# A change to a kernel

A Trainium2 kernel in Tile. Each change is traced through the code before it is run; then its result is given, and at the end why.

## The inputs

From the reference program:

~~~python
D_MODEL = 1024
BATCH = 1
SEQ = 256
DEPTH = 1
MEM_LEN = 256
POOL_WINDOWS = (2, 4, 8, 16)
POOL_GROUPS = 4
POOL_GROUP_DIM = D_MODEL // 8
POOL_DIM = POOL_GROUPS * POOL_GROUP_DIM
MLA_HEADS = 8
QK_NOPE_DIM = 128
QK_ROPE_DIM = 64
V_HEAD_DIM = 128
Q_LORA_RANK = 384
KV_LORA_RANK = 256
MLA_V_DIM = MLA_HEADS * V_HEAD_DIM
ROPE_THETA = 10000.0
Q_BLOCK = 128
XATTN_HEADS = 4
XATTN_HEAD_DIM = 128
XATTN_DIM = XATTN_HEADS * XATTN_HEAD_DIM
N_BRANCHES = 3
IN_SPLIT_SIZES = (POOL_DIM, Q_LORA_RANK, KV_LORA_RANK, QK_ROPE_DIM, XATTN_DIM, N_BRANCHES * D_MODEL)
D_IN = sum(IN_SPLIT_SIZES)
N_GROUPS = 4
EXPERTS_PER_GROUP = 8
N_EXPERTS = N_GROUPS * EXPERTS_PER_GROUP
TOP_K = 2
D_EXPERT = D_MODEL // 4
MOE_BLOCK = 128
RMS_EPS = 1e-6
NEG_INF = -1e30
N_HEADS = 16
HEAD_DIM = D_MODEL // N_HEADS
N_MIXERS = 2
CHUNK = 64
LEFT_CHUNKS = 8
BAND = (LEFT_CHUNKS + 1) * CHUNK
REL_CLIP = 128
N_REL = (CHUNK - 1) + REL_CLIP + 1
N_A_LAYERS = (DEPTH + N_MIXERS - 1) // N_MIXERS
def setup_inputs(seed=0):
    out = dict(first_inputs(seed))
    for name, value in second_inputs(seed + 1).items():
        if name != "x":
            out[name + "_2"] = value
    return out
def setup_inputs(seed=0):
    import zlib
    import numpy as np
    out = dict(_drawn_inputs(seed))
    spreads = {}
    factors = {'gate_b': 3.337,
     'mem_norm_g': 2.777,
     'b_router_group': 8.0,
     'b_router_expert': 2.71,
     'g_post_mix_2': 3.501,
     'g_pre_ffn_2': 3.595,
     'g_post_ffn_2': 4.84}
    for name, (base, spread) in spreads.items():
        noise = np.random.default_rng([zlib.crc32(name.encode()), seed]).standard_normal(out[name].shape)
        drawn = base * np.exp(spread * noise) if base else spread * noise
        out[name] = __import__('jax').numpy.asarray(drawn.astype(out[name].dtype))
    for name, factor in factors.items():
        out[name] = (out[name] * factor).astype(out[name].dtype)
    return out
~~~

## The kernel

This version passes the check below. Parts that the changes do not touch are left out, as marked.

~~~python
import math
from collections import deque
from contextlib import ExitStack
import numpy as np
import concourse.bass as bass
import concourse.tile as tile
from concourse import mybir
from concourse.bass import ds
from concourse._compat import with_exitstack
F32 = mybir.dt.float32
F32R = mybir.dt.float32r
BF = mybir.dt.bfloat16
I32 = mybir.dt.int32
AF = mybir.ActivationFunctionType
OP = mybir.AluOpType
AX = mybir.AxisListType.X
EPS = 1e-6
NEG = -1.0e30
CAP = 32
C_ID, C_IOTA, C_IOT0, C_INVF, C_MASK, C_LST, C_END = 0, 128, 160, 192, 224, 352, 480
GAINS = [("mix_norm_g", 1024), ("q_norm_g", 384), ("kv_norm_g", 256), ("mem_norm_g", 1024),
         ("ffn_norm_g", 1024), ("final_norm_g", 1024), ("g_pre_mix_2", 1024), ("g_post_mix_2", 1024),
         ("g_pre_ffn_2", 1024), ("g_post_ffn_2", 1024), ("b_router_group", 4), ("b_router_expert", 32)]
G_OFF = {}
_o = 0
for _n, _w in GAINS:
    G_OFF[_n] = (_o, _w)
    _o += _w
G_LEN = _o
def _chunk_list():
    r = np.arange
    c = [("kv", "w_in", 0, 8, r(896, 1152)), ("q0", "w_in", 0, 8, r(512, 768)),
         ("q1", "w_in", 0, 8, np.concatenate([r(768, 896), r(1152, 1216)])),
         ("uk", "w_uk", 0, 2, r(1024)), ("uv", "w_uv", 0, 2, r(1024)),
         ("uqr", "w_uq", 0, 3, np.concatenate([h * 192 + 128 + r(64) for h in range(8)])),
         ("uqn0", "w_uq", 0, 3, np.concatenate([h * 192 + r(128) for h in range(0, 4)])),
         ("uqn1", "w_uq", 0, 3, np.concatenate([h * 192 + r(128) for h in range(4, 8)])),
         ("mk0", "w_mem_kv", 0, 8, r(0, 256)), ("mk1", "w_mem_kv", 0, 8, r(256, 512)),
         ("xq0", "w_in", 0, 8, r(1216, 1472)), ("xq1", "w_in", 0, 8, r(1472, 1728)),
         ("u0", "w_in", 0, 8, r(0, 256)), ("u1", "w_in", 0, 8, r(256, 512)),
         ("mv0", "w_mem_kv", 0, 8, r(512, 768)), ("mv1", "w_mem_kv", 0, 8, r(768, 1024))]
    def gate(i, j):
        return [(f"ga{i}_{j}", "w_in", 0, 8, 1728 + i * 1024 + j * 256 + r(256))]
    c += gate(0, 0)
    for i, (n, src, kt) in enumerate((("brp", "w_br_pool", 4), ("brm", "w_br_mla", 8), ("brx", "w_br_mem", 4))):
        for j in range(4):
            if i < 2 or j < 3:
                c += gate(i + (j == 3), (j + 1) % 4)
            c += [(f"{n}{j}", src, 0, kt, j * 256 + r(256))]
            if i == 2 and j:
                c += [(f"wo{j - 1}", "w_out", (j - 1) * 256, 2, r(1024))]
    c += [("wo3", "w_out", 768, 2, r(1024))]
    b1 = len(c)
    def qkv(n, g):
        return [(f"b{n}{g}", "w_qkv_2", 0, 8, "qkv".index(n) * 1024 + g * 256 + r(256))]
    for g in range(4):
        c += qkv("k", g) + qkv("q", g) + qkv("v", g)
    for g in range(4):
        c += [(f"bo{g}", "w_o_2", g * 256, 2, r(1024))]
    for i in range(12):
        if i < 11:
            c += [(f"fg{i}", "w_gate_2", 0, 8, i * 256 + r(256)), (f"fu{i}", "w_up_2", 0, 8, i * 256 + r(256))]
        if i:
            c += [(f"fd{i - 1}", "w_down_2", (i - 1) * 256, 2, r(1024))]
    return c, b1
CHUNKS, N_B1 = _chunk_list()
C_OFF, _o = {}, 0
for _c in CHUNKS:
    _n, _w = _c[0], _c[3] * len(_c[4])
    if _n[:3] not in ("brp", "brx"):
        C_OFF[_n] = (_o, _w, 0, 1)
        _o += 128 * _w
    elif int(_n[3]) % 2 == 0:
        for _i in range(2):
            C_OFF[_n[:3] + str(int(_n[3]) + _i)] = (_o, _w, _i, 2)
        _o += 256 * _w
C_LEN = _o
def _constants():
    c = np.zeros((128, C_END), np.float32)
    i = np.arange(128)
    c[:, C_ID:C_ID + 128] = np.eye(128)
    c[:, C_MASK:C_MASK + 128] = np.where(i[None, :] <= i[:, None], 0.0, NEG)
    c[:, C_LST:C_LST + 128] = i[:, None] < i[None, :]
    c[:, C_IOTA:C_IOTA + 32] = np.arange(1, 33)
    c[:, C_IOT0:C_IOT0 + 32] = np.arange(32)
    c[:, C_INVF:C_INVF + 32] = (1.0 / (10000.0 ** (np.arange(0, 64, 2) / 64.0))).astype(np.float32)
    s = np.arange(256)
    pool = np.zeros((128, 4, 384), np.float32)
    for g, w in enumerate((2, 4, 8, 16)):
        d = s[None, :] - s[:, None]
        a = np.where((d >= 0) & (d < w), 1.0 / np.minimum(s + 1, w)[None, :], 0.0) - (d == 0)
        pool[:, g, :256] = a[:128]
        pool[:, g, 256:] = a[128:, 128:]
    return c, pool.reshape(128, 1536)
def layout(I):
    f = lambda n: np.ascontiguousarray(np.asarray(I[n]))
    W = {n: f(n)[0] for n in ("w_in", "w_uq", "w_uk", "w_uv", "w_mem_kv", "w_br_pool", "w_br_mla", "w_br_mem", "w_out",
                              "w_qkv_2", "w_o_2", "w_gate_2", "w_up_2", "w_down_2")}
    wd = np.empty(C_LEN, np.float32)
    for name, src, k0, kt, cols in CHUNKS:
        o, n, i, m = C_OFF[name]
        a = W[src][k0:k0 + kt * 128][:, cols].reshape(kt, 128, len(cols)).transpose(1, 0, 2)
        wd[o:o + 128 * n * m].reshape(128, m, n)[:, i] = a.reshape(128, n)
    turned = lambda n: np.ascontiguousarray(f(n)[0].reshape(256, 8, 128).transpose(2, 1, 0).reshape(128, 2048))
    c, pool = _constants()
    gb = f("gate_b")[0].reshape(3, 8, 128).transpose(2, 0, 1).reshape(128, 24)
    psc = f("pool_scale")[0].reshape(4, 128).T
    gmx, gme = (f(n)[0].reshape(8, 128).T for n in ("mix_norm_g", "mem_norm_g"))
    q, k = np.arange(128)[:, None], np.arange(128)[None, :]
    rb = f("rel_bias_2")[0]
    diag = rb[:, np.clip(q - k, -63, 128) + 63]
    diag = np.where((q < 64) & (k >= 64), np.float32(NEG), diag)
    off = rb[:, np.clip(q + 128 - k, -63, 128) + 63]
    bias = np.stack([off, diag], axis=2)
    return {
        "x": f("x")[0], "xT": turned("x"), "memT": turned("mem"),
        "pos": np.ascontiguousarray(f("positions")[0].reshape(2, 128).T),
        "wd": wd, "cst": c, "cpool": pool,
        "vecs": np.ascontiguousarray(np.concatenate([gb, psc, gmx, gme], axis=1)),
        "gains": np.concatenate([f(n).reshape(-1) for n, _ in GAINS]),
        "poolw": np.ascontiguousarray(f("pool_w")[0].transpose(1, 0, 2).reshape(128, 512)),
        "wr": np.ascontiguousarray(np.concatenate([f("w_router_group")[0], f("w_router_expert")[0]], axis=1).reshape(128, 288)),
        "bias": np.ascontiguousarray(bias.transpose(1, 0, 2, 3).reshape(128, 4096)),
        "weg": f("w_gate_e")[0], "weu": f("w_up_e")[0], "wed": f("w_down_e")[0],
    }
def body(ctx, tc, I, out, dbg=None, until=None, cfg=None):
    nc = tc.nc
    cfg = dict(dict(ia=0, ip=3, iw=(1, 3), io=2, s8=23, s4=2, s2=3, x1=2, s1=5, sm=16, la=2, la1=4, la2=2, la4=3, e2=2, e4=2, e5=4, laq=1, lq=(0, 1), lak=2, lav=2, warm=14, la3=(4, 5), dm=(17, 16, 12), d0=6, d1=3, d2=13, d3=14, at3=(1,0), db=14, d4=5, wide=2,
                    slow={"fg0", "fu0", "uqn1"}, native=set() | {f"eu{2 * i + 1}" for i in range(16)}), **(cfg or {}))
    dbg = dbg or {}
    SB = ctx.enter_context(tc.tile_pool(name="sb", bufs=1))
    PS = ctx.enter_context(tc.tile_pool(name="ps", bufs=8, space=bass.MemoryType.PSUM))
    ctx.enter_context(tc.manual_schedule())
    cnt = [0]
    def nm(s):
        cnt[0] += 1
        return f"{s}_{cnt[0]}"
    def slots(tag):
        def new(shape, dt=F32, name=tag):
            return SB.tile(shape, dt, tag=tag, bufs=cfg[tag], name=nm(name))
        return new
    s8, s4, s2, s1, sm = (slots(t) for t in ("s8", "s4", "s2", "s1", "sm"))
    def keep(shape, dt=F32, name="k"):
        n = nm(name)
        return SB.tile(shape, dt, tag=n, bufs=1, name=n)
    def bank(shape, dt=F32, name="ps"):
        return PS.tile(shape, dt, tag="ps", bufs=8, name=nm(name))
    def dump(name, t):
        if name in dbg:
            nc.gpsimd.dma_start(dbg[name], t)
    act, dve, pe, pool = nc.scalar, nc.vector, nc.tensor, nc.gpsimd
    def copy(eng, o, i):
        if eng is act:
            act.activation(o, i, AF.Copy)
        else:
            dve.tensor_copy(o, i)
    def split(hi, lo, src):
        act.activation(hi, src, AF.Copy)
        dve.tensor_sub(lo, src, hi.bitcast(F32))
    LAST = {f"ed{e}": None for e in range(28, 32)}
    bias = {}
    def load_bias(g, eng):
        bias[g] = s4([128, 4, 256], name="bias")
        eng.dma_start(bias[g].rearrange("p h k -> p (h k)"), I["bias"][:, 1024 * g:1024 * g + 1024])
    BY_K = {"kv", "q0", "q1", "mv0", "mv1", "u0", "u1", "bv0", "bv1", "bv2", "bv3", "fg0", "fu0"}
    class Stream:
        def __init__(self, items):
            self.items, self.raw, self.parts = items, {}, {}
            self.units, self.first = [], []
            for c, (n, ap, shape) in enumerate(items):
                self.first.append(len(self.units))
                whole = n[0] == "e" or n in cfg["native"] or int(np.prod(shape[1:])) <= 1024
                self.units += [(c, h, 1 if whole else 2) for h in range(1 if whole else 2)]
            self.nl = self.nu = self.i = 0
            self.depth, self.la, self.later = cfg["d0"], cfg["la"], None
        def load(self, pieces=1):
            n, ap, shape = self.items[self.nl]
            if self.nl in self.raw:
                self.nl += 1
                return
            t = s8([128, 2048], name="raw")
            w = ap.shape[1] // pieces
            if n in LAST:
                LAST[n] = [(v.rearrange("p (j n) -> p j n", j=2)) for v in (t, ap)]
                parts = [(n, 0, 512)] + [(m, c, 256) for c in (512, 768) for m in LAST if n == "ed31"]
                for m, c, w in parts:
                    o, i = LAST[m]
                    nc.sync.dma_start(o[:, :, c:c + w], i[:, :, c:c + w])
            else:
                for i in range(pieces):
                    nc.sync.dma_start(t[:, i * w:i * w + w], ap[:, i * w:i * w + w])
            self.raw[self.nl] = t
            if C_OFF.get(n, (0, 0, 0, 1))[3] == 2:
                self.raw[self.nl + 2] = t[:, w // 2:w]
            self.nl += 1
            if n in ("bq0", "bv0"):
                load_bias(int(n == "bv0"), nc.sync)
        def conv(self):
            c, h, nh = self.units[self.nu]
            n, ap, shape = self.items[c]
            if self.nl <= c:
                self.load()
            kt, w = shape[1], int(np.prod(shape[1:]))
            src = self.raw[c][:, :w].rearrange("p (k n) -> p k n", k=kt)
            if nh == 2:
                if n in BY_K:
                    src = src[:, h * kt // 2:(h + 1) * kt // 2]
                else:
                    src = src[:, :, h * (w // kt) // 2:(h + 1) * (w // kt) // 2]
            if n[0] == "e" or n in cfg["native"]:
                self.parts[self.nu] = (src,)
            else:
                kt, nw = src.shape[1:]
                t = s8([128, 2, 1024], F32R, name="hilo")
                hi, lo = (t[:, i, :kt * nw].rearrange("p (k n) -> p k n", k=kt) for i in range(2))
                act.activation(hi, src, AF.Copy)
                slow = n in cfg["slow"]
                if slow:
                    second = lambda: pool.tensor_tensor(out=lo, in0=src, in1=hi.bitcast(F32), op=OP.subtract)
                else:
                    second = lambda: dve.tensor_sub(lo, src, hi.bitcast(F32))
                if self.later is None or slow:
                    second()
                else:
                    self.later.append(second)
                self.parts[self.nu] = hi, lo
            if h == nh - 1:
                self.raw.pop(c)
            self.nu += 1
            while self.nl < min(c + 1 + self.depth, len(self.items)):
                self.load()
        def upto(self, n):
            while self.nu < min(n, len(self.units)):
                self.conv()
        def early(self, n):
            self.later = later = []
            self.upto(self.first[self.i + n])
            self.later = None
            return lambda: [f() for f in later]
        def halves(self, name):
            assert self.items[self.i][0] == name, (self.items[self.i][0], name)
            u = self.first[self.i]
            for h in range(self.units[u][2]):
                self.upto(u + h + 1 + self.la)
                yield self.parts.pop(u + h)
            self.i += 1
        def next(self, name):
            assert self.items[self.i][0] == name, (self.items[self.i][0], name)
            u = self.first[self.i]
            n = self.units[u][2]
            self.upto(u + n + self.la)
            self.i += 1
            return [self.parts.pop(u + h) for h in range(n)]
    def dense(cs):
        r = []
        for n, _, _, kt, cols in cs:
            o, w, i, m = C_OFF[n]
            r.append((n, I["wd"][o:o + 128 * w * m].rearrange("(p n) -> p n", p=128), (128, kt, len(cols))))
        return r
    def expert(n, e):
        j = 2 if n == "wed" else 8
        return [(f"e{n[2]}{e}", I[n][e].rearrange("(p j) f -> p (j f)", j=j), (128, j, 2048 // j))]
    items = dense(CHUNKS[:N_B1])
    for q in range(8):
        for n in ("weg", "weu", "wed"):
            for e in range(4 * q, 4 * q + 4):
                items += expert(n, e)
    items += dense(CHUNKS[N_B1:])
    W = Stream(items)
    def wide_row(name, t, eng):
        o, w = G_OFF[name]
        eng.dma_start(t, bass.AP(tensor=I["gains"].tensor, offset=I["gains"].offset + o, ap=[[0, 128], [1, w]]))
    def gain(name, eng=pool, t=None):
        t = s4([128, G_OFF[name][1]], name="g") if t is None else t
        wide_row(name, t, eng)
        return t
    def rsqrt(m, r=None):
        n = m.shape[-1]
        t, y = sm([128, n]), sm([128, n])
        r = sm([128, n]) if r is None else r
        dve.tensor_scalar(r.bitcast(I32), m.bitcast(I32), -0.5, 0x5F3759DF, op0=OP.mult, op1=OP.add)
        dve.tensor_mul(t, r, r)
        dve.tensor_mul(y, t, m)
        dve.scalar_tensor_tensor(y, y, -10.0 / 3, y, op0=OP.add, op1=OP.mult)
        dve.scalar_tensor_tensor(r, y, 5.0, r, op0=OP.add, op1=OP.mult)
        dve.tensor_mul(t, r, r)
        dve.scalar_tensor_tensor(t, t, -27.0 / 1024, m, op0=OP.mult, op1=OP.mult)
        dve.scalar_tensor_tensor(r, t, 0.5625, r, op0=OP.add, op1=OP.mult)
        return r
    def rstd(ss, d):
        m = sm([128, ss.shape[-1]])
        dve.tensor_scalar(m, ss, 1.0 / d, EPS, op0=OP.mult, op1=OP.add)
        return rsqrt(m)
    def square_sum(src, acc):
        w = src.shape[-1]
        j = s2([128, 1024], BF, name="junk")
        act.activation(j[:, :w], src, AF.Square, accum_out=acc)
    def transposed(src, tt, b, hi, lo, whole=None):
        take_turned(turn(src, b), tt, b, hi, lo, whole)
    def turn(src, b):
        p = bank([128, 4, 128])
        for k in range(4):
            pe.transpose(p[:, k], src[:, (4 * b + k) * 128:(4 * b + k + 1) * 128], ident)
        return p
    def take_turned(p, tt, b, hi, lo, whole=None):
        o = [t[:, 4 * b:4 * b + 4, tt * 128:tt * 128 + 128] for t in (hi, lo, whole) if t is not None]
        if whole is not None:
            copy(act, o[2], p)
            p = o[2]
        split(o[0], o[1], p)
    def pieces(w, n0, n, kt):
        if w[0][0].shape[1] == kt:
            width = w[0][0].shape[2]
            c = slice(n0 % width, n0 % width + n)
            return [tuple(t[:, :, c] for t in w[n0 // width]) + (0,)]
        return [tuple(t[:, :, n0:n0 + n] for t in p) + (i * p[0].shape[1],) for i, p in enumerate(w)]
    def mm_tok(o, x, w, tt, n0=0, first=True, last=True, part="hl"):
        kt = x[0].shape[1]
        xs = slice(tt * 128, tt * 128 + 128)
        ps = pieces(w, n0, o.shape[-1], kt)
        if "h" in part:
            for hi, lo, k0 in ps:
                for k in range(hi.shape[1]):
                    pe.matmul(o, x[0][:, k0 + k, xs], hi[:, k], start=first and k0 + k == 0, stop=False)
                    pe.matmul(o, x[1][:, k0 + k, xs], hi[:, k], start=False, stop=False)
        if "l" in part:
            for hi, lo, k0 in ps:
                for k in range(hi.shape[1]):
                    pe.matmul(o, x[0][:, k0 + k, xs], lo[:, k], start=False, stop=last and k0 + k == kt - 1)
    def mm_col(o, x, w, b):
        kt = x[0].shape[1]
        (hi, lo, _), = pieces(w, b * 128, 128, kt)
        for k in range(kt):
            pe.matmul(o, hi[:, k], x[0][:, k], start=k == 0, stop=False)
            pe.matmul(o, hi[:, k], x[1][:, k], start=False, stop=False)
        for k in range(kt):
            pe.matmul(o, lo[:, k], x[0][:, k], start=False, stop=k == kt - 1)
    def col_chunk(name, x):
        p = bank([128, 2, 256])
        b = 0
        for w in W.halves(name):
            for i in range(w[0].shape[2] // 128):
                mm_col(p[:, b], x, [w], i)
                b += 1
        return p
    def tok_chunk(name, x):
        w = W.next(name)
        p = bank([128, 2, w[0][0].shape[2]])
        for tt in range(2):
            mm_tok(p[:, tt], x, w, tt)
        return p
    def accumulators():
        return [[bank([128, 512], name="acc") for _ in range(2)] for _ in range(2)]
    def k_part(w, acc, x, tt, first, last):
        for n in range(2):
            mm_tok(acc[tt][n], x, w, tt, n * 512, first, last)
    def k_chunk(name, acc, x, first, last):
        for n, w in enumerate(W.halves(name)):
            for tt in range(2):
                mm_tok(acc[tt][n], x, [w], tt, 0, first, last)
    cst, tri = keep([128, C_MASK], name="cst"), s1([128, 2, 128], name="tri")
    vecs = keep([128, 44], name="vecs")
# ... lines 363 to 372 left out
    for tt in range(2):
# ... lines 374 to 389 left out
    def row_factors(r, eng=act):
        p = bank([128, 256])
        for tt in range(2):
            pe.matmul(p[:, tt * 128:tt * 128 + 128], r[:, tt:tt + 1].to_broadcast([128, 128]), ident, start=True, stop=True)
        t = s1([128, 256], name="rows")
        copy(eng, t, p)
        return t
# ... lines 397 to 405 left out
    hT = s8([128, 8, 256], F32R, name="hT"), s8([128, 8, 256], F32R, name="hT")
    W.la = 0
    def x_parts(k0):
        for k in range(k0, k0 + 4):
            g = vecs[:, 28 + k:29 + k]
            act.activation(hT[0][:, k], xr[:, k], AF.Copy, scale=g)
            dve.scalar_tensor_tensor(hT[1][:, k], xr[:, k], g, hT[0][:, k].bitcast(F32), op0=OP.mult, op1=OP.subtract)
    x_parts(0)
    w = W.next("kv")
    x_parts(4)
    for i, (hi, lo) in enumerate(w):
# ... lines 417 to 427 left out
    MAGIC, PI = 12582912.0, 3.1415925
    for tt in range(2):
# ... lines 430 to 450 left out
    ssl, ssq = sm([128, 2]), sm([128, 2, 2])
    w = W.next("q0")
    for tt in range(2):
        square_sum(X[:, tt], ss[:, tt:tt + 1])
    for tt in range(2):
        square_sum(p_kv[tt], ssl[:, tt:tt + 1])
    dve.tensor_scalar(mx, ss, 1.0 / 1024, EPS, op0=OP.mult, op1=OP.add)
    W.la = cfg["la"]
    def latent_rstd(ss, d):
        dve.tensor_scalar(ss, ss, 1.0 / d, None, op0=OP.mult)
        dve.scalar_tensor_tensor(ss, mx, EPS, ss, op0=OP.mult, op1=OP.add)
        return rsqrt(ss)
    rl = latent_rstd(ssl, 256)
    ckv, cq = s2([128, 2, 256], name="ckv"), s4([128, 2, 384], name="cq")
    for tt in range(2):
# ... lines 466 to 468 left out
        for tt in range(2):
# ... lines 470 to 473 left out
    def latent(src, k0, kn, dst):
        p = bank([128, 2, 256])
        for k in range(kn):
            for tt in range(2):
                pe.transpose(p[:, k, tt * 128:tt * 128 + 128], src[:, tt, (k0 + k) * 128:(k0 + k + 1) * 128], ident)
        split(dst[0][:, k0:k0 + kn], dst[1][:, k0:k0 + kn], p[:, :kn])
    W.la = cfg["laq"]
    w = W.next("q1")
    p_q1 = [bank([128, 192]) for _ in range(2)]
    for part in "hl":
        for tt in range(2):
            mm_tok(p_q1[tt], hT, w, tt, part=part)
        if part == "h":
            latent(ckv, 0, 2, ckvT)
            W.upto(W.first[W.i] + 4)
            W.la = cfg["lak"]
    for tt in range(2):
        square_sum(p_q0[tt], ssq[:, 0, tt:tt + 1])
# ... lines 492 to 494 left out
    for tt in range(2):
# ... lines 496 to 499 left out
    knT = s8([128, 8, 256], name="knT")
    w = W.next("uk")
    for b in range(4):
        p = bank([128, 2, 256])
# ... lines 504 to 506 left out
    V = s8([128, 2, 1024], name="v")
    W.la = cfg["lav"]
    w = W.next("uv")
    W.la = cfg["la1"]
    for tt in range(2):
        for n in range(2):
# ... lines 513 to 515 left out
            if (tt, n) == cfg["lq"]:
                for k0, kn in ((0, 2), (2, 1)):
                    latent(cq, k0, kn, cqT)
                W.upto(W.first[W.i] + 4)
    rx_rows = row_factors(rx)
    hb = keep([128, 24], name="hb")
    act.activation(hb, vecs[:, :24], AF.Copy, scale=0.5)
    KVM = s8([128, 2, 1024], name="kvm")
    kmT = KVM[:, 0].rearrange("p (a b) -> p a b", a=4)
    VM = KVM[:, 1].rearrange("p (a b) -> p a b", a=2)
    def memk(i, p):
        dve.tensor_mul(kmT[:, 2 * i:2 * i + 2], p, rm_rows[:, None, :].to_broadcast([128, 2, 256]))
    def memv(i):
        p = tok_chunk(f"mv{i}", memT)
        for tt in range(2):
            act.activation(VM[:, tt, 256 * i:256 * i + 256], p[:, tt], AF.Copy, scale=rm[:, tt:tt + 1])
    def rope(o, src, tt, nh):
        t = s2([128, 8, 64], name="rt")[:, :nh]
        dve.tensor_mul(o, src, cc[:, tt, None, :].to_broadcast([128, nh, 64]))
        dve.tensor_mul(t[:, :, 0:32], src[:, :, 32:64], sn[:, tt, None, 0:32].to_broadcast([128, nh, 32]))
        dve.tensor_mul(t[:, :, 32:64], src[:, :, 0:32], sn[:, tt, None, 32:64].to_broadcast([128, nh, 32]))
        dve.tensor_add(o, o, t)
# ... lines 538 to 553 left out
    for tt in range(2):
# ... lines 555 to 557 left out
    QR = s8([128, 2, 1024], name="qr")
    qr = QR[:, 0].rearrange("p (a b c) -> p a b c", a=2, b=8)
    qrT = QR[:, 1].rearrange("p (a b) -> p a b", a=4)
    w = W.next("uqr")
    for tt in range(2):
        p = bank([128, 8, 64])
# ... lines 564 to 571 left out
    W.depth = cfg["d1"]
    qnT = s8([128, 8, 256], name="qnT")
    def uqn(g):
        w = W.next(f"uqn{g}")
        for b in range(2):
            p = bank([128, 2, 256])
            for i in range(2):
                mm_col(p[:, i], cqT, w, 2 * b + i)
            copy(act, qnT[:, 4 * g + 2 * b:4 * g + 2 * b + 2], p)
# ... lines 581 to 584 left out
    for tt in range(2):
# ... lines 586 to 601 left out
    def soft_max(s, nh, scale, src=None):
        src = s if src is None else src
        mx, nx, su, rc = sm([128, 4]), sm([128, 4]), sm([128, 4]), sm([128, 4])
        dve.tensor_reduce(mx[:, :nh], src, axis=AX, op=OP.max)
        dve.tensor_scalar(nx[:, :nh], mx[:, :nh], -scale, None, op0=OP.mult)
        for h in range(nh):
            act.activation(s[:, h], src[:, h], AF.Exp, bias=nx[:, h:h + 1], scale=scale, accum_out=su[:, h:h + 1])
        return s, nh, su, rc
    def soft_div(s, nh, su, rc):
        dve.reciprocal(rc[:, :nh], su[:, :nh])
        for h in range(nh):
            dve.tensor_scalar(s[:, h], s[:, h], rc[:, h:h + 1], None, op0=OP.mult)
    class Heads:
        def __init__(self, g, pairs, score, mask_fn, scale, value, take):
            self.g, self.pairs, self.score, self.mask_fn = g, pairs, score, mask_fn
            self.scale, self.value, self.take = scale, value, take
            self.at = {h: (i, j) for i, hs in enumerate(pairs) for j, h in enumerate(hs)}
        def scores(self):
            self.p1 = [bank([128, 2, 256]) for _ in self.pairs]
            self.p0 = [bank([128, 2, 128]) for _ in self.pairs]
            for p, qt, n in ((self.p1, 1, 256), (self.p0, 0, 128)):
                for j in range(2):
                    for i, hs in enumerate(self.pairs):
                        self.score(p[i][:, j], 4 * self.g + hs[j], qt, n)
            t = s8([128, 3, 512], name="s")
            self.s1 = [t[:, i].rearrange("p (a b) -> p a b", a=2) for i in range(2)]
            self.s0 = t[:, 2].rearrange("p (a b) -> p a b", a=4)
        def soft(self):
            self.st = []
            for i in range(2):
                self.mask_fn(self.s1[i], self.p1[i], [4 * self.g + h for h in self.pairs[i]], 1)
                self.st.append(soft_max(self.s1[i], 2, self.scale))
            for k, hs in enumerate(self.pairs):
                self.mask_fn(self.s0[:, 2 * k:2 * k + 2], self.p0[k], [4 * self.g + h for h in hs], 0)
            self.st.append(soft_max(self.s0, 4, self.scale))
        def div(self):
            for st in self.st:
                soft_div(*st)
        def turn(self):
            self.pt = s8([128, 4, 384], name="pT")
            for h in range(4):
                b, j = self.at[h]
                pt = bank([128, 384])
                pe.transpose(pt[:, 128:256], self.s1[b][:, j, 0:128], ident)
                pe.transpose(pt[:, 256:384], self.s1[b][:, j, 128:256], ident)
                pe.transpose(pt[:, 0:128], self.s0[:, 2 * b + j], ident)
                copy(act if h % 2 else dve, self.pt[:, h], pt)
        def outputs(self):
            for i in range(2):
                po = bank([128, 2, 256])
                for h in (2 * i, 2 * i + 1):
                    self.value(po, 4 * self.g + h, self.pt[:, h])
                self.take(2 * self.g + i, po)
    def score_mla(o, h, qt, n):
        qs = slice(qt * 128, qt * 128 + 128)
        pe.matmul(o, qnT[:, h, qs], knT[:, h, 0:n], start=True, stop=False)
        pe.matmul(o, qrT[:, h // 2, qs], krT[:, h % 2, 0:n], start=False, stop=True)
    def mask_mla(s, p, hs, qt):
        if qt:
            copy(act, s[:, :, 0:128], p[:, :, 0:128])
        k = slice(128 * qt, 128 * qt + 128)
        dve.tensor_add(s[:, :, k], p[:, :, k], mask[:, None, :].to_broadcast([128, 2, 128]))
    def value_mla(po, h, pt):
        o = po[:, h % 2]
        vs = slice(h * 128, h * 128 + 128)
        pe.matmul(o, V[:, 0, vs], pt[:, 0:256], start=True, stop=False)
        pe.matmul(o[:, 128:256], V[:, 1, vs], pt[:, 256:384], start=False, stop=True)
    def take_mla(i, po):
        split(yT["mla"][0][:, 2 * i:2 * i + 2], yT["mla"][1][:, 2 * i:2 * i + 2], po)
    yT = {"mla": tuple(s8([128, 8, 256], F32R, name="mla") for _ in range(2))}
    XU = s8([128, 2, 1024], name="xu")
    xqT = XU[:, 0].rearrange("p (a b) -> p a b", a=4)
    u = XU[:, 1].rearrange("p (a b) -> p a b", a=2)
    def xq(i):
        dve.tensor_mul(xqT[:, 2 * i:2 * i + 2], col_chunk(f"xq{i}", hT), rx_rows[:, None, :].to_broadcast([128, 2, 256]))
    def up(i):
        p = tok_chunk(f"u{i}", hT)
        for tt in range(2):
            act.activation(u[:, tt, 256 * i:256 * i + 256], p[:, tt], AF.Copy, scale=rx[:, tt:tt + 1])
    gate = {}
    def gates(i, j):
        p = col_chunk(f"ga{i}_{j}", hT)
        gate[i, j] = t = s2([128, 2, 256], name="gate")
        dve.tensor_mul(t, p, rx_rows[:, None, :].to_broadcast([128, 2, 256]))
        for b in range(2):
            c = i * 8 + 2 * j + b
            act.activation(t[:, b], t[:, b], AF.Tanh, bias=hb[:, c:c + 1], scale=0.5)
    merged, mh = [], {}
    def branch(i, j):
        if not merged:
            merged.append(s8([128, 8, 256], name="merged"))
        m, g = merged[0][:, 2 * j:2 * j + 2], gate.pop((i, j))
        p = col_chunk("br" + "pmx"[i] + str(j), yT[("pool", "mla", "mem")[i]])
# ... lines 695 to 704 left out
    A = [Heads(g, ((0, 1), (2, 3)), score_mla, mask_mla, 192 ** -0.5, value_mla, take_mla) for g in range(2)]
# ... lines 706 to 708 left out
    xq(1)
    A[0].div()
    up(0)
    A[0].turn()
# ... lines 713 to 731 left out
    memv(1)
    A[1].div()
    gates(0, 0)
    A[1].turn()
    sx = s8([128, 4, 2, 256], name="sx")
    st = []
    for i in range(2):
        for qt in range(2):
            p = bank([128, 2, 256])
            for h in range(2):
                pe.matmul(p[:, h], xqT[:, 2 * i + h, qt * 128:qt * 128 + 128], kmT[:, 2 * i + h], start=True, stop=True)
            st.append(soft_max(sx[:, 2 * i + qt], 2, 128 ** -0.5, p))
    for b in range(2):
        p = bank([128, 2, 256])
# ... lines 746 to 760 left out
    for h in range(4):
# ... lines 762 to 765 left out
        copy(act if h % 2 else dve, tx[:, h], p)
    W.depth, W.la = cfg["d2"], cfg["la2"]
    gates(0, 2)
    for i in range(2):
# ... lines 770 to 786 left out
    BIG = 3.0e38
    L = keep([128, 2, 40], name="L")
# ... lines 789 to 793 left out
    for i in range(3):
        for j in range(4):
            if (i, j) == cfg["at3"]:
                W.depth = cfg["d3"]
            if i or j:
                if j < 3 and (i, j) > (0, 1):
                    gates(i, j + 1)
# ... lines 801 to 812 left out
    H = s8([128, 2, 1024], name="h2")
    ssx = sm([128, 2, 2])
    XG = [s4([128, 8, 128], name="xg") for _ in range(2)]
# ... lines 816 to 818 left out
    def seed(tt, n):
        acc2.append(bank([128, 512], name="acc"))
        pe.matmul(acc2[-1], ident, X1[:, tt, n * 512:n * 512 + 512], start=True, stop=False)
    def x1(tt, n):
        s = slice(n * 512, n * 512 + 512)
        dve.tensor_add(X1[:, tt, s], X1[:, tt, s], acc[tt][n])
        square_sum(X1[:, tt, s], ssx[:, tt, n:n + 1])
    def turn_x1(tt, b):
        p = bank([128, 4, 128])
        for k in range(4):
            pe.transpose(p[:, k], xj[tt][:, 4 * b + k], ident)
        return p
    w, h = W.next("wo3"), mh.pop(3)
    k_part(w, acc, h, 0, False, True)
    mm_tok(acc[1][0], h, w, 1, 0, False, True)
# ... lines 834 to 851 left out
    for tt in range(2):
# ... lines 853 to 857 left out
    for tt in range(2):
        act.activation(H[:, tt], X1[:, tt], AF.Copy, scale=r[:, tt:tt + 1])
    for tt in range(2):
# ... lines 861 to 866 left out
    for tt in range(2):
        dve.max(mg[:, tt], L[:, tt, 0:8])
    dve.tensor_copy(rpg[:, :, 0:1], mg[:, :, 0:1])
    for tt in range(2):
        dve.match_replace(eg[:, tt], rpg[:, tt], L[:, tt, 0:8], BIG)
    dve.tensor_scalar(pen, eg[:, :, 0:4], 0.5 * BIG, NEG, op0=OP.is_lt, op1=OP.mult)
    for tt in range(2):
        dve.tensor_add(em[:, tt].rearrange("p (g e) -> p g e", g=4), L[:, tt, 8:40].rearrange("p (g e) -> p g e", g=4),
                       pen[:, tt, :, None].to_broadcast([128, 4, 8]))
    for tt in range(2):
        dve.max(me[:, tt], em[:, tt])
    dve.tensor_copy(rpe[:, :, 0:2], me[:, :, 0:2])
    for tt in range(2):
        dve.match_replace(er[:, tt], rpe[:, tt], em[:, tt], BIG)
    M = keep([128, 2, 32], BF, name="M")
# ... lines 882 to 892 left out
    OH = {}
    def onehot(q):
        t = s1([128, 2, 4, 32], name="oh")
        for tt in range(2):
            dve.tensor_tensor(out=t[:, tt], in0=rk[:, tt, 4 * q:4 * q + 4, None].to_broadcast([128, 4, 32]),
                              in1=iota1[:, None, :].to_broadcast([128, 4, 32]), op=OP.is_equal)
        OH[q] = t
    onehot(0)
    def gather(q):
        hj = [H[:, tt].rearrange("p (q j) -> p j q", j=8) for tt in range(2)]
        for b in range(2):
            p = bank([128, 4, 128], name="gat")
            for k in range(4):
                for tt in range(2):
                    pe.matmul(p[:, k], hj[tt][:, 4 * b + k], OH[q][:, tt].rearrange("p e s -> p (e s)"), start=tt == 0, stop=tt == 1)
            if b:
                dve.tensor_mul(XG[q % 2][:, 4:8], p, gcol[:, 4:8, None].to_broadcast([128, 4, 128]))
            else:
                for k in range(4):
                    act.activation(XG[q % 2][:, k], p[:, k], AF.Copy, scale=gcol[:, k:k + 1])
# ... lines 913 to 917 left out
    for tt in range(2):
# ... lines 919 to 925 left out
    for tt in range(2):
# ... lines 927 to 937 left out
        for tt in range(2):
# ... lines 939 to 964 left out
    def guard():
        rv = nc.values_load(mosti[0:1, 0:1], min_val=0, max_val=256)
        with tc.If(rv > CAP):
            overflow()
    W.la, W.depth = 0, cfg["dm"][0]
    W.upto(W.first[W.i] + 1)
    gather(0)
    PT, G = {}, {}
    def combine_weights(q):
        p = bank([128, 256], name="ptp")
        o = OH.pop(q)
        for tt in range(2):
            t = s1([128, 4, 32], name="ohw")
            pool.tensor_tensor(out=t, in0=o[:, tt], in1=Wt[:, tt, 4 * q:4 * q + 4, None].to_broadcast([128, 4, 32]),
                               op=OP.mult)
            pe.transpose(p[:, tt * 128:tt * 128 + 128], t.rearrange("p e s -> p (e s)"), ident)
        PT[q] = s1([128, 256], name="pt")
        copy(act, PT[q], p)
    def gate_up(q, n, width):
        if n == "g":
            G[q] = bank([128, 2, 256], name="gu")
        for e0 in range(0, 4, width):
            w = {e: W.next(f"e{n}{4 * q + e}")[0][0] for e in range(e0, e0 + width)}
            for k in range(8):
                for e in w:
                    s = slice(32 * e, 32 * e + 32)
                    pe.matmul(G[q][s, int(n == "u")], XG[q % 2][:, k, s], w[e][:, k], start=k == 0, stop=k == 7)
    def act_mul(q):
        g = G.pop(q)
        sl, a = s1([128, 256], name="silu"), s1([128, 2, 128], name="act")
        act.activation(sl, g[:, 0], AF.Silu)
        dve.tensor_mul(a, sl.rearrange("p (q j) -> p j q", j=2), g[:, 1].rearrange("p (q j) -> p j q", j=2))
        return a
    def act_T(q, a):
        t = bank([128, 2, 128], name="aT")
        for j in range(2):
            pe.transpose(t[:, j], a[:, j], ident)
        G[q] = s1([128, 2, 128], name="at")
        copy(act, G[q], t)
    def down(q, w, y, c=0, n=512):
        for j in range(2):
            for e in w:
                s = slice(32 * e, 32 * e + 32)
                pe.matmul(y[s, :n], G[q][:, j, s], w[e][:, j, c:c + n], start=j == 0, stop=j == 1)
    def take_down(q, y, eng, c=0, n=512):
        copy(eng, Y[:, q % 2, c:c + n], y[:, :n])
    def combine(q, c=0, n=512, tts=(0, 1)):
        for tt in tts:
            pe.matmul(acc[tt][c // 512][:, c % 512:c % 512 + n], PT[q][:, tt * 128:tt * 128 + 128], Y[:, q % 2, c:c + n],
                      start=False, stop=q == 7 and (c + n) % 512 == 0)
    for q in range(8):
        W.depth = cfg["dm"][min(q, len(cfg["dm"]) - 1)]
        width = 4 if q < cfg["wide"] else 2
        gate_up(q, "g", width)
        if q < 7:
            onehot(q + 1)
        if q == 0:
            guard()
        combine_weights(q)
        gate_up(q, "u", width)
        if q == 5:
            GG = s8([128, 2, 1024], name="gg")
            g_fp, g_fin = GG[:, 0], GG[:, 1]
            for t, n in ((g_fp, "g_pre_mix_2"), (g_fin, "final_norm_g")):
                pool.dma_start(t[0:1], I["gains"][None, G_OFF[n][0]:G_OFF[n][0] + 1024])
        if q == 7:
            W.depth = cfg["d4"]
        a = act_mul(q)
        if q:
            combine(q - 1)
        act_T(q, a)
        if q == 6:
            for n in (512, 0):
                s = slice(n, n + 512)
                p = [bank([128, 512]) for _ in range(2)]
                for i in range(2):
                    pe.matmul(p[i], ident[0:1, 0:1].to_broadcast([1, 128]), GG[0:1, i, s], start=True, stop=True)
                act.activation(g_fin[:, s], p[1], AF.Copy)
                dve.tensor_mul(g_fp[:, s], p[0], g_fin[:, s])
        if q < 7:
            gather(q + 1)
        if q:
            combine(q - 1, 512)
        else:
            Y = s8([128, 2, 1024], name="Y")
        y = [bank([128, 512], name="y") for _ in range(2)]
        if q == 7:
            width = 4
        for e0 in range(0, 4, width):
            w = {e: W.next(f"ed{4 * q + e}")[0][0] for e in range(e0, e0 + width)}
            down(q, w, y[0])
            if q < 7:
                down(q, w, y[1], 512)
        take_down(q, y[0], act)
        if q < 7:
            take_down(q, y[1], dve, 512)
    XF, XP = s8([128, 2, 1024], name="x2g"), s8([128, 2, 1024], name="x2gg")
    sa, sb = sm([128, 2, 2]), sm([128, 2, 2])
    hT = s8([128, 8, 256], F32R, name="hT"), s8([128, 8, 256], F32R, name="hT")
    def xp(tt, n):
        s = slice(n * 512, n * 512 + 512)
        dve.tensor_mul(XP[:, tt, s], acc[tt][n], g_fp[:, s])
    combine(7)
    for tt in range(2):
        xp(tt, 0)
        square_sum(acc[tt][0], sa[:, tt, 0:1])
    down(7, w, y[1], 512, 256)
    take_down(7, y[1], dve, 512, 256)
    pt = [turn(XP[:, 0], 0)]
    y = bank([128, 256], name="y")
    down(7, w, y, 768, 256)
    take_down(7, y, dve, 768, 256)
    pt.append(turn(XP[:, 1], 0))
    hl = [[t[:, 4 * b:4 * b + 4, tt * 128:tt * 128 + 128] for t in hT] for b in range(2) for tt in range(2)]
    for tt in range(2):
        act.activation(hl[tt][0], pt[tt], AF.Copy)
    second_k = W.early(1)
    combine(7, 512, 256)
    for tt in range(2):
        combine(7, 768, 256, (tt,))
        xp(tt, 1)
    pt += [turn(XP[:, tt], 1) for tt in range(2)]
    for tt in range(2):
        dve.tensor_sub(hl[tt][1], pt[tt], hl[tt][0].bitcast(F32))
    for i in range(2, 4):
        split(*hl[i], pt[i])
    for tt in range(2):
        square_sum(acc[tt][1], sa[:, tt, 1:2])
    if "x2" in dbg:
        for tt in range(2):
            for n in range(2):
                t = s2([128, 512], name="dbg")
                copy(act, t, acc[tt][n])
                nc.gpsimd.dma_start(dbg["x2"][:, tt, n * 512:n * 512 + 512], t)
    if until == "x2":
        return
    second_k()
    W.la = cfg["la4"]
    second = W.early(cfg["e2"])
    second()
    for tt in range(2):
        for n in range(2):
            s = slice(n * 512, n * 512 + 512)
            dve.tensor_mul(XF[:, tt, s], acc[tt][n], g_fin[:, s])
            square_sum(XF[:, tt, s], sb[:, tt, n:n + 1])
    def factors_2():
        s, m = sm([128, 2, 2]), sm([128, 2, 2])
        dve.tensor_add(s[:, 0], sa[:, :, 0], sa[:, :, 1])
        dve.tensor_add(s[:, 1], sb[:, :, 0], sb[:, :, 1])
        dve.tensor_scalar(m[:, 0], s[:, 0], 1.0 / 1024, EPS, op0=OP.mult, op1=OP.add)
        dve.tensor_scalar(m[:, 1], s[:, 1], 1.0 / 1024, None, op0=OP.mult)
        dve.scalar_tensor_tensor(m[:, 1], m[:, 0], EPS, m[:, 1], op0=OP.mult, op1=OP.add)
        r = rsqrt(m.rearrange("p a b -> p (a b)"), keep([128, 4], name="r2"))
        r8 = keep([128, 2], name="r8")
        dve.tensor_scalar(r8, r[:, 2:4], 0.125, None, op0=OP.mult)
        return r[:, 0:2], r[:, 2:4], r8
    oT = s8([128, 8, 256], F32R, name="oT"), s8([128, 8, 256], F32R, name="oT")
    KQV = {}
    def proj(n, g):
        if n == "k":
            KQV[g] = s8([128, 3, 2, 256], name="kqv")
        return tok_chunk(f"bv{g}", hT) if n == "v" else col_chunk(f"b{n}{g}", hT)
    def take(n, g, p):
        o = KQV[g][:, "kqv".index(n)]
        if n == "k":
            dve.tensor_mul(o, p, r12_rows[:, None, :].to_broadcast([128, 2, 256]))
        elif n == "q":
            copy(act, o, p)
        else:
            for tt in range(2):
                act.activation(o[:, tt], p[:, tt], AF.Copy, scale=r12[:, tt:tt + 1])
    def score_2(o, h, qt, n):
        b = 64 * (h % 2)
        t, i = KQV[h // 4], (h % 4) // 2
        pe.matmul(o, t[b:b + 64, 1, i, qt * 128:qt * 128 + 128], t[b:b + 64, 0, i, 0:n], start=True, stop=True)
    def mask_2(s, p, hs, qt):
        for i, h in enumerate(hs):
            dve.scalar_tensor_tensor(s[:, i], p[:, i], r8[:, qt:qt + 1], bias[h // 4][:, h % 4, 128 - 128 * qt:256],
                                     op0=OP.mult, op1=OP.add)
    def value_2(po, h, pt):
        b = 64 * (h % 2)
        v = KQV[h // 4][:, 2]
        vs = slice((h % 4) * 64, (h % 4) * 64 + 64)
        o = po[b:b + 64, 0]
        pe.matmul(o, v[:, 0, vs], pt[:, 0:256], start=True, stop=False)
        pe.matmul(o[:, 128:256], v[:, 1, vs], pt[:, 256:384], start=False, stop=True)
    def take_2(i, po):
        split(oT[0][:, i], oT[1][:, i], po[:, 0])
    def wo2(g, tt, w):
        k_part(w, acc2, tuple(t[:, 2 * g:2 * g + 2] for t in oT), tt, g == 0, g == 3)
    A = [Heads(g, ((0, 2), (1, 3)), score_2, mask_2, 1.0, value_2, take_2) for g in range(4)]
    second = W.early(1 + cfg["e2"])
    p = {"k": proj("k", 0)}
    r1, r12, r8 = factors_2()
    second()
    second = W.early(1 + cfg["e2"])
    p["q"] = proj("q", 0)
    r12_rows = row_factors(r12)
    for n in "kq":
        take(n, 0, p[n])
    second()
    take("v", 0, proj("v", 0))
    X3 = XF
    for tt in range(2):
        act.activation(X3[:, tt], XF[:, tt], AF.Copy, scale=r1[:, tt:tt + 1])
    dump("x3", X3)
    for g in range(3):
        A[g].scores()
        A[g].soft()
        if g < 2:
            load_bias(g + 2, act)
        take("k", g + 1, proj("k", g + 1))
        take("q", g + 1, proj("q", g + 1))
        A[g].div()
        take("v", g + 1, proj("v", g + 1))
        A[g].turn()
        A[g].outputs()
    A[3].scores()
    A[3].soft()
    GG = s8([128, 2, 1024], name="gg")
    g_po, g_pf = gain("g_post_mix_2", t=GG[:, 0]), gain("g_pre_ffn_2", t=GG[:, 1])
    acc2 = accumulators()
    for g in range(2):
        w = W.next(f"bo{g}")
        for tt in range(2):
            wo2(g, tt, w)
    A[3].div()
    w = [W.next("bo2")]
    wo2(2, 0, w[0])
    A[3].turn()
    A[3].outputs()
    w.append(W.next("bo3"))
    def square_sums(acc, n, ss=None):
        ss = sm([128, 2]) if ss is None else ss
        square_sum(acc[n], ss[:, n:n + 1])
        return ss
    def post_rstd(ss, eps, r):
        m = sm([128, 1])
        dve.scalar_tensor_tensor(m, ss[:, 0:1], 1.0 / 1024, eps, op0=OP.mult, op1=OP.add)
        dve.scalar_tensor_tensor(m, ss[:, 1:2], 1.0 / 1024, m, op0=OP.mult, op1=OP.add)
        return rsqrt(m, r)
    XP, X4 = s8([128, 2, 1024], name="x4g"), s8([128, 2, 1024], name="x4")
    hT = s8([128, 8, 256], F32R, name="hT"), s8([128, 8, 256], F32R, name="hT")
    r, ss4, m4, r4 = keep([128, 2]), sm([128, 2, 2]), keep([128, 2]), keep([128, 2])
    def x4_mul(tt, n):
        s = slice(n * 512, n * 512 + 512)
        dve.tensor_mul(X4[:, tt, s], acc2[tt][n], g_po[:, s])
    def x4(tt, ss):
        post_rstd(ss, eps1, r[:, tt:tt + 1])
        for n in range(2):
            s = slice(n * 512, n * 512 + 512)
            dve.scalar_tensor_tensor(X4[:, tt, s], X4[:, tt, s], r[:, tt:tt + 1], X3[:, tt, s], op0=OP.mult, op1=OP.add)
            dve.tensor_mul(XP[:, tt, s], X4[:, tt, s], g_pf[:, s])
    def x4_rstd(tt):
        m = m4[:, tt:tt + 1]
        for n in range(2):
            square_sum(X4[:, tt, n * 512:n * 512 + 512], ss4[:, tt, n:n + 1])
        dve.scalar_tensor_tensor(m, ss4[:, tt, 0:1], 1.0 / 1024, eps1, op0=OP.mult, op1=OP.add)
        dve.scalar_tensor_tensor(m, ss4[:, tt, 1:2], 1.0 / 1024, m, op0=OP.mult, op1=OP.add)
        rsqrt(m, r4[:, tt:tt + 1])
    wo2(3, 0, w[1])
    ss = square_sums(acc2[0], 1, square_sums(acc2[0], 0))
    for n in range(2):
        x4_mul(0, n)
    x4(0, ss)
    wo2(2, 1, w[0])
    wo2(3, 1, w[1])
    pt = [turn(XP[:, 0], b) for b in range(2)]
    ss = square_sums(acc2[1], 0)
    for b in range(2):
        x4_mul(1, b)
        take_turned(pt[b], 0, b, *hT)
    x4(1, square_sums(acc2[1], 1, ss))
    second = W.early(cfg["e5"])
    w = [W.next("fg0"), W.next("fu0")]
    pg, pu = bank([128, 2, 256]), bank([128, 2, 256])
    mm_tok(pg[:, 0], hT, w[0], 0)
    mm_tok(pu[:, 0], hT, w[1], 0)
    for b in range(2):
        transposed(XP[:, 1], 1, b, *hT)
    x4_rstd(0)
    mm_tok(pg[:, 1], hT, w[0], 1)
    x4_rstd(1)
    second()
    mm_tok(pu[:, 1], hT, w[1], 1)
    dump("x4", X4)
    g_pf2 = gain("g_post_ffn_2")
    FA = {}
    for i in range(12):
        if i < 11:
            if i % 2 == 0:
                fa = s8([128, 2, 2, 2, 256], F32R, name="fa")
            f = fa[:, i % 2]
            FA[i] = f[:, 0], f[:, 1]
            sg = s2([128, 2, 256], name="sg")
            if i == 0:
                for tt in range(2):
                    act.activation(sg[:, tt], pg[:, tt], AF.Silu, scale=r4[:, tt:tt + 1])
                dve.tensor_mul(sg, sg, pu)
            else:
                pg = col_chunk(f"fg{i}", hT)
                if i == 1:
                    r4_rows = row_factors(r4)
                dve.tensor_mul(sg, pg, r4_rows[:, None, :].to_broadcast([128, 2, 256]))
                act.activation(sg, sg, AF.Silu)
                if i == 1:
                    p = bank([128, 2, 256])
                    for b in range(2):
                        for tt in range(2):
                            pe.transpose(p[:, b, tt * 128:tt * 128 + 128], sg0[:, tt, b * 128:b * 128 + 128], ident)
                    split(*FA[0], p)
                pu = col_chunk(f"fu{i}", hT)
                dve.tensor_mul(sg, sg, pu)
                split(f[:, 0], f[:, 1], sg)
            sg0 = sg
        if i == 0:
            acc3 = accumulators()
        elif i < 10:
            k_chunk(f"fd{i - 1}", acc3, FA.pop(i - 1), i == 1, False)
    O = s8([128, 2, 1024], name="o")
    w = [W.next(f"fd{i}") for i in (9, 10)]
    dve.tensor_scalar(m4, m4, EPS, None, op0=OP.mult)
    for tt in range(2):
        for i in range(2):
            k_part(w[i], acc3, FA[9 + i], tt, False, i == 1)
        ss = square_sums(acc3[tt], 1, square_sums(acc3[tt], 0))
        for n in range(2):
            s = slice(n * 512, n * 512 + 512)
            if (tt, n) == (1, 1):
                act.activation(O[:, tt, s], acc3[tt][n], AF.Copy)
                pool.tensor_tensor(out=O[:, tt, s], in0=O[:, tt, s], in1=g_pf2[:, s], op=OP.mult)
            else:
                dve.tensor_mul(O[:, tt, s], acc3[tt][n], g_pf2[:, s])
        post_rstd(ss, m4[:, tt:tt + 1], r[:, tt:tt + 1])
        for n in range(2):
            s = slice(n * 512, n * 512 + 512)
            dve.scalar_tensor_tensor(O[:, tt, s], O[:, tt, s], r[:, tt:tt + 1], X4[:, tt, s], op0=OP.mult, op1=OP.add)
            nc.sync.dma_start(out[tt * 128:tt * 128 + 128, s], O[:, tt, s])
def kernel(**inputs):
    import concourse.bacc as _bacc
    from concourse.bass_utils import run_bass_kernel_spmd as _run
    arrays = layout(inputs)
    nc = _bacc.Bacc("TRN2", target_bir_lowering=False, num_devices=1)
    I = {n: nc.dram_tensor(f"in_{n}_dram", a.shape, mybir.dt.from_np(a.dtype), kind="ExternalInput").ap()
         for n, a in arrays.items()}
    out = nc.dram_tensor("out_0_dram", (256, 1024), F32, kind="ExternalOutput").ap()
    with tile.TileContext(nc) as tc:
        with ExitStack() as ctx:
            body(ctx, tc, I, out)
    r = _run(nc, [{f"in_{n}_dram": a for n, a in arrays.items()}], core_ids=[0])
    return np.asarray(r.results[0]["out_0_dram"]).reshape(1, 256, 1024)
~~~

## The check

Each version is built for the chip and then run in the instruction-level simulator with its race detector on. The run must end, and the outputs must be finite and agree with the reference within bounds. A version can fail by a data race, a semaphore race, a deadlock, NaN or inf, wrong values, a read of memory that it has not written, or a refusal by the build. The simulator fills memory that was never written with NaN and refuses most reads of bytes that still belong to an earlier tile. Tile gives a tile its slot at its first write; tiles of one tag take their slots in the order in which the code first writes them, while other ready work may be reordered; a deadlock over slots is found when the kernel is built. The race detector takes semaphore waits and drains, with what follows from them, as order. Queue order serves between TensorE's matmuls and transposes, except in the row-tile case below; on another engine it does not order a compute instruction's write after an earlier compute instruction's read, whatever the distance. It also counts as data races, when nothing orders them, two engines on one PSUM bank and 32-partition quadrant, reads included; two matmuls from different row tiles of one tiling mode into one bank and quadrant; and two Pool instructions in which different Q7 cores both read or both write the same 16 partitions, the cores being counted from each operand's start partition. A wait on an engine's compute instruction covers its earlier compute instructions. Most reads of SBUF or PSUM bytes last written under another tensor's name are refused, padding included.

## Change 1, to the kernel above

~~~diff
--- before.py
+++ after.py
@@ -126,7 +126,7 @@
 def body(ctx, tc, I, out, dbg=None, until=None, cfg=None):
     nc = tc.nc
     cfg = dict(dict(ia=0, ip=3, iw=(1, 3), io=2, s8=23, s4=2, s2=3, x1=2, s1=5, sm=16, la=2, la1=4, la2=2, la4=3, e2=2, e4=2, e5=4, laq=1, lq=(0, 1), lak=2, lav=2, warm=14, la3=(4, 5), dm=(17, 16, 12), d0=6, d1=3, d2=13, d3=14, at3=(1,0), db=14, d4=5, wide=2,
-                    slow={"fg0", "fu0", "uqn1"}, native=set() | {f"eu{2 * i + 1}" for i in range(16)}), **(cfg or {}))
+                    slow={"uqn1"}, native=set() | {f"eu{2 * i + 1}" for i in range(16)}), **(cfg or {}))
     dbg = dbg or {}
     SB = ctx.enter_context(tc.tile_pool(name="sb", bufs=1))
     PS = ctx.enter_context(tc.tile_pool(name="ps", bufs=8, space=bass.MemoryType.PSUM))
@@ -1180,20 +1180,24 @@
         A[g].turn()
         A[g].outputs()
     A[3].scores()
+    W.upto(W.first[W.i] + 4)
     A[3].soft()
+    A[3].div()
     GG = s8([128, 2, 1024], name="gg")
     g_po, g_pf = gain("g_post_mix_2", t=GG[:, 0]), gain("g_pre_ffn_2", t=GG[:, 1])
     acc2 = accumulators()
-    for g in range(2):
-        w = W.next(f"bo{g}")
-        for tt in range(2):
-            wo2(g, tt, w)
-    A[3].div()
-    w = [W.next("bo2")]
-    wo2(2, 0, w[0])
+    w = {0: W.next("bo0")}
+    for tt in range(2):
+        wo2(0, tt, w[0])
+    w[1] = W.next("bo1")
+    wo2(1, 0, w[1])
     A[3].turn()
+    wo2(1, 1, w[1])
     A[3].outputs()
-    w.append(W.next("bo3"))
+    w[2] = W.next("bo2")
+    wo2(2, 0, w[2])
+    w[3] = W.next("bo3")
+    W.upto(W.first[W.i + 2])
     def square_sums(acc, n, ss=None):
         ss = sm([128, 2]) if ss is None else ss
         square_sum(acc[n], ss[:, n:n + 1])
@@ -1222,19 +1226,20 @@
         dve.scalar_tensor_tensor(m, ss4[:, tt, 0:1], 1.0 / 1024, eps1, op0=OP.mult, op1=OP.add)
         dve.scalar_tensor_tensor(m, ss4[:, tt, 1:2], 1.0 / 1024, m, op0=OP.mult, op1=OP.add)
         rsqrt(m, r4[:, tt:tt + 1])
-    wo2(3, 0, w[1])
+    wo2(3, 0, w[3])
     ss = square_sums(acc2[0], 1, square_sums(acc2[0], 0))
     for n in range(2):
         x4_mul(0, n)
     x4(0, ss)
-    wo2(2, 1, w[0])
-    wo2(3, 1, w[1])
+    wo2(2, 1, w[2])
+    wo2(3, 1, w[3])
     pt = [turn(XP[:, 0], b) for b in range(2)]
     ss = square_sums(acc2[1], 0)
     for b in range(2):
         x4_mul(1, b)
         take_turned(pt[b], 0, b, *hT)
     x4(1, square_sums(acc2[1], 1, ss))
+    W.la = 0
     second = W.early(cfg["e5"])
     w = [W.next("fg0"), W.next("fu0")]
     pg, pu = bank([128, 2, 256]), bank([128, 2, 256])
@@ -1248,6 +1253,7 @@
     second()
     mm_tok(pu[:, 1], hT, w[1], 1)
     dump("x4", X4)
+    W.la = cfg["la4"]
     g_pf2 = gain("g_post_ffn_2")
     FA = {}
     for i in range(12):
~~~

### Trace

1. Hunks in order.
 - cfg: `slow` loses fg0 and fu0, so their `lo` halves move from Pool to DVE.
 - After `A[3].scores()`: `W.upto(W.first[W.i] + 4)` touches s8 hilo tiles. `A[3].div()` moves directly behind `soft`.
 - The bo0 to bo3 products are reordered around `turn` and `outputs` (PSUM acc2, tag ps), and `w` becomes a dict. `W.upto(W.first[W.i + 2])` is added after `W.next("bo3")`.
 - The later `wo2` calls index `w[2]` and `w[3]`.
 - `W.la = 0` stands before `W.early(cfg["e5"])`, and `W.la = cfg["la4"]` returns before the feed-forward loop.

2. State at `A[3].scores()`. la is 3 and depth is d4 = 5. `W.next("bv3")` ran `upto(u + 2 + 3)`, after which bo0h0, bo0h1 and bo1h0 are converted. Loading reached c + 1 + 5 with c = bo1, so the raws held are bo1, bo2, bo3, fg0, fu0 and fg1. Live s8 tiles: 6 raw, 3 hilo, X3, two oT and KQV[3], 13 in all. The old hT had its last read in bv3, and the old XP earlier.

3. Does the first `upto` overflow s8? W.i is bo0, so `first + 4` adds only bo1h1. Hilo becomes 4, a peak of 14 before raw bo1 ends. No load follows, since nl already meets bo1 + 6. The count is 13 after it, 14 with the `s` tile, and 15 with GG. The limit is 23.

4. The bo sequence by hand.
 - `W.next("bo0")`: up to bo2h0, loads fu1. Raw 6, hilo 5, X3, oT 2, KQV, s, GG: 17. `wo2(0, tt)` for both tt frees two: 15.
 - `W.next("bo1")`: bo2h1, bo3h0, loads fd0. Raw 6, hilo 5: 17.
 - `turn` adds pT: 18, and then `s` ends. `wo2(1, 1)` frees the bo1 pair: 15. `outputs` frees pT and KQV[3]: 13.
 - `W.next("bo2")`: bo3h1, fg0h0, loads fg2. Raw 6, hilo 5, four others: 15.
 - `W.next("bo3")`: fg0h1, fu0h0, loads fu2. Raw 6, hilo 7: 17.
 - `W.upto(W.first[W.i + 2])`: W.i is fg0, so the bound is first[fg1] and only fu0h1 is added. Raw 5, hilo 8, four others: 17.

5. Next come X4 and XP, then the new hT pair. Even if nothing were freed, 17 + 4 = 21. In the code `wo2(2, 1, w[2])` and `wo2(3, 1, w[3])` read the bo tiles for the last time before `take_turned` writes hT, so the actual figure is lower. No tile needs a slot that only a later same-tag first write could free.

6. `early(4)` with W.i = fg0 gives first[fd0], hence fg1 and fu1, four units. By then X3, GG, oT and the bo tiles are past their last reads in `x4(1, ...)` and `wo2`. Live before: raw 5, hilo 4, XP, X4, hT 2 = 13. After: raw 5 (fd0, fg2, fu2, fd1, fg3), hilo 8, four others = 17. The passing code went on to fd0h0 here; la = 0 stops that, so pressure falls.

7. Could a `lo` be read while its subtraction is still deferred? With fg0 and fu0 out of `slow`, converting them inside `early` would append to `later`, and `mm_tok(pg[:, 0], hT, w[0], 0)` precedes `second()`. Step 4 shows all four units converted before `early`, while `self.later` is None; `if self.later is None or slow: second()` then issues the subtraction at once. With la = 0 `W.next("fg0")` has bound first + 2 and converts nothing, and `W.next("fu0")` likewise. The deferred ones are fg1 and fu1, written by `second()` before the loop reads them. The last unit, fu0h1, is precisely what the second `upto` supplies.

8. Is the moved subtraction legal? `dve.tensor_sub(lo, src, hi.bitcast(F32))` has both inputs and output in SBUF, all starting at partition 0, so no pair of inputs lies in different quadrants. It is the form every other split chunk except uqn1 uses, with the same fp32 difference. The shapes stay the BY_K ones: src is [128, 4, 256] per half, 1024 elements, filling the hilo half completely; `pieces` sees shape[1] = 4 against kt = 8 and yields k0 = 0 and 4.

9. `div` directly after `soft`: `soft_div` reads `su`, written by the Exp `accum_out`, and scales `s` in place. `turn` reads `s` afterwards. sm tiles: three calls with mx, nx, su, rc make 12, under 16, and no new sm tile lies between. The DVE waits there for ACT's Exp, and those Exps need the masks and `nx`, written ahead of them. ACT's new bo1h1 conversion waits on a raw already loaded and a free slot, so no cycle forms.

10. Accumulation order per acc2 bank.
 - tt = 0: g = 0, 1, 2, then 3 by `wo2(3, 0, w[3])`.
 - tt = 1: g = 0, 1 (after turn), 2, 3.
 - `start` holds only for g == 0 with k0 + k == 0, `stop` for g == 3. By the Trainium skill's PSUM page a first matmul clears flags over its own bank and written quadrants; each acc2 tile is a [128, 512] fp32 bank of its own, so transposes in between cannot clear them.
 - `wo2(g)` reads oT blocks 2g and 2g + 1. Blocks 6 and 7 come from `A[3].outputs()`, which stands before `wo2(3, 0, ...)`. Blocks 0 to 5 come from the earlier loop.

11. PSUM slots. `scores` takes four banks, all read by the masks in `soft`; acc2 takes four. `turn` uses one bank per head, each copied out in its own iteration, so four banks rotate beside acc2. `outputs` takes two in turn. Inserting `wo2(1, 1, w[1])` between them opens no bank. Later: acc2 4, pt 2, pg and pu 2 is 8. The pt pair is read by `take_turned` before pg and pu are written, as in the unchanged lines.

12. Row tiles: `value_2` outputs go to partitions 64 * (h % 2), with a contraction over all 128 rows, so only column tiles differ. `score_2` does use two row tiles, but its pairs ((0, 2), (1, 3)) keep each bank to one parity, and neither function is edited.

13. Loop entry: la is 3 again before i = 1, and `halves("fg1")` asks for u + 1 + 3, which is already converted. Its second half asks for first[fg1] + 5, fd0h0. Hilo and raw return to the passing pattern: at fg1's first half 17 plus fa is 18, with XP already dead. `w` is rebound to a list before `w[0]`, `w[1]` are used for fg0 and fu0, and the `next` name asserts hold in order bo0, bo1, bo2, bo3, fg0, fu0.

14. Weighing: no fault was found. The riskiest new access is the read of fg0 and fu0 `lo` ahead of `second()`; it is closed by `W.upto(W.first[W.i + 2])`, which runs with `later` None. Slots peak at 21 of 23 at most, and the left-out branch and overflow are not touched. The forecast is that the version passes.

Verdict before the run: it passes the check (chance of passing: 90 in 100).

### Result

The version passed the check. It also gave the right result on a Trainium2 chip.

## Why change 1 passed

A near version read memory that it had not written, or went out of bounds:

~~~text
RuntimeError: Attempt to read data for sbuf tensor hilo_852_6020 (id: 619) accessed memory that's potentially conflicting with
  - hilo_779_5631 (line 140, 
~~~

From that version to this one:

~~~diff
--- before.py
+++ after.py
@@ -1181,4 +1181,5 @@
         A[g].outputs()
     A[3].scores()
+    W.upto(W.first[W.i] + 4)
     A[3].soft()
     A[3].div()
@@ -1189,10 +1190,13 @@
     for tt in range(2):
         wo2(0, tt, w[0])
-    for g in (1, 2):
-        w[g] = W.next(f"bo{g}")
-        wo2(g, 0, w[g])
+    w[1] = W.next("bo1")
+    wo2(1, 0, w[1])
     A[3].turn()
+    wo2(1, 1, w[1])
     A[3].outputs()
+    w[2] = W.next("bo2")
+    wo2(2, 0, w[2])
     w[3] = W.next("bo3")
+    W.upto(W.first[W.i + 2])
     def square_sums(acc, n, ss=None):
         ss = sm([128, 2]) if ss is None else ss
@@ -1228,6 +1232,6 @@
         x4_mul(0, n)
     x4(0, ss)
-    for g in (1, 2, 3):
-        wo2(g, 1, w[g])
+    wo2(2, 1, w[2])
+    wo2(3, 1, w[3])
     pt = [turn(XP[:, 0], b) for b in range(2)]
     ss = square_sums(acc2[1], 0)
@@ -1236,4 +1240,5 @@
         take_turned(pt[b], 0, b, *hT)
     x4(1, square_sums(acc2[1], 1, ss))
+    W.la = 0
     second = W.early(cfg["e5"])
     w = [W.next("fg0"), W.next("fu0")]
@@ -1249,4 +1254,5 @@
     mm_tok(pu[:, 1], hT, w[1], 1)
     dump("x4", X4)
+    W.la = cfg["la4"]
     g_pf2 = gain("g_post_ffn_2")
     FA = {}
~~~

The risky place is `mm_tok(pu[:, 0], hT, w[1], 0)`, which reads every `lo` of fu0 before `second()`. Inside `early`, `conv` writes `hi` but appends the DVE subtraction to `later`. In the kernel before the change, fg0 and fu0 were in `slow`, so `second()` ran at once; the change removes that protection.

`W.next("bo3")`, with la 3, converts only as far as fu0's first half. `W.upto(W.first[W.i + 2])` stands outside `early`, with W.i at fg0, so its bound is the first unit of fg1 and it converts fu0's second half while `later` is None. `early(4)` then defers only fg1 and fu1, and `second()` runs before the loop reads them.

The near version lacks that line. There fu0's second half is converted inside `early(4)`, and the product reads its `lo` before any instruction has written it. The message fits: a read for one `hilo` tile met bytes of an older `hilo` tile, likely this unit's, since the message names no chunk. The deciding rule is the check's own: most reads of bytes last written under another tensor's name are refused.

The `W.la = 0` line adds nothing: with la 3, `W.next("fg0")` and `W.next("fu0")` ask for at most fu1's first half, which `early(4)` has already converted.

The trace in hindsight. Step 7 decided it, with step 4's count: all four units of fg0 and fu0 are converted before `early`, and fu0's second half is the one the added `upto` supplies. The near run bears that out.

Step 6 is false in "The passing code went on to fd0h0 here": with la 3, `W.next("fu0")` asks for first[fu0] + 5, ending at fu1's first half, so nothing beyond `early(4)` was converted and la = 0 lowers no pressure.

Step 13 is false in "17 plus fa is 18": by then the four fg0 and fu0 hilo tiles and XP are dead, which leaves 5 raw, 4 hilo, X4 and two hT, 12; fa, first written only after fg1's product, would make 13.

The pass settles the slot and bank doubts of steps 3 to 5 and 11.

To carry over. When a chunk leaves a set whose conversions are issued at once, count which of its units are first converted inside the deferring window, and check that each deferred write is issued before the first product that reads it.
